# A change to a kernel

A Trainium2 kernel in Tile. Each change is traced through the code before it is run; then its result is given, and at the end why.

## The inputs

From the reference program:

~~~python
D_MODEL = 1024
BATCH = 1
SEQ = 2048
DEPTH = 2
DEC_BATCH = 8
DEC_SEQ = 8
PAST_LEN = 1024
PAGE_SIZE = 128
N_EVEN = (DEPTH + 1) // 2
N_ODD = DEPTH // 2
POOL_WIDTH = D_MODEL // 2
POOL_WINDOWS = (2, 4, 8, 16)
POOL_GROUPS = len(POOL_WINDOWS)
POOL_GROUP_DIM = POOL_WIDTH // POOL_GROUPS
POOL_BUF = max(POOL_WINDOWS) - 1
DA_HEADS = 4
DA_QK_DIM = 64
DA_V_DIM = 2 * DA_QK_DIM
DA_WIDTH = DA_HEADS * DA_V_DIM
DA_QK_WIDTH = DA_HEADS * 2 * DA_QK_DIM
ROT_DIM = DA_QK_DIM // 4
ROPE_THETA = 500000.0
Q_BLOCK = 128
GLA_HEADS = 4
GLA_K_DIM = D_MODEL // 2 // GLA_HEADS
GLA_V_DIM = D_MODEL // GLA_HEADS
GLA_GATE_RANK = 16
GLA_TAU = 16.0
GLA_CHUNK = 64
EVEN_IN = 2 * POOL_WIDTH + 2 * DA_QK_WIDTH + 2 * DA_WIDTH
EVEN_SPLITS = (POOL_WIDTH, 2 * POOL_WIDTH, 2 * POOL_WIDTH + DA_QK_WIDTH,
               2 * POOL_WIDTH + 2 * DA_QK_WIDTH, 2 * POOL_WIDTH + 2 * DA_QK_WIDTH + DA_WIDTH)
EVEN_OUT_IN = POOL_WIDTH + DA_WIDTH
ODD_OUT_IN = GLA_HEADS * GLA_V_DIM
def setup_inputs(seed: int = 0) -> dict:
    key = jax.random.key(seed)
    ks = jax.random.split(key, 24)
    def nrm(k, shape, scale=1.0):
        return jax.random.normal(k, shape, jnp.float32) * scale
    n_pages = PAST_LEN // PAGE_SIZE
    n_used = DEC_BATCH * n_pages
    n_pool = n_used + max(1, n_used // 4)
    page_table = jax.random.permutation(ks[0], n_pool)[:n_used].reshape(DEC_BATCH, n_pages).astype(jnp.int32)
    return {
        'x_prompt': nrm(ks[1], (BATCH, SEQ, D_MODEL)),
        'x_sample': nrm(ks[2], (DEC_BATCH, DEC_SEQ, D_MODEL)),
        'cache_k': nrm(ks[3], (n_pool, N_EVEN, PAGE_SIZE, DA_HEADS, 2 * DA_QK_DIM)),
        'cache_v': nrm(ks[4], (n_pool, N_EVEN, PAGE_SIZE, DA_HEADS, DA_V_DIM)),
        'state_pool': nrm(ks[5], (DEC_BATCH, N_EVEN, POOL_BUF, POOL_WIDTH)),
        'state_gla': nrm(ks[6], (DEC_BATCH, N_ODD, GLA_HEADS, GLA_K_DIM, GLA_V_DIM)),
        'page_table': page_table,
        'w_in_even': nrm(ks[7], (N_EVEN, D_MODEL, EVEN_IN), D_MODEL ** -0.5),
        'w_pool_lin': nrm(ks[8], (N_EVEN, POOL_GROUPS, POOL_GROUP_DIM, POOL_GROUP_DIM), POOL_GROUP_DIM ** -0.5),
        'pool_scale': 1.0 + nrm(ks[9], (N_EVEN, POOL_WIDTH), 0.1),
        'diff_lambda_params': nrm(ks[10], (N_EVEN, 4, DA_QK_DIM), 0.1),
        'subln_w': 1.0 + nrm(ks[11], (N_EVEN, DA_V_DIM), 0.1),
        'w_out_even': nrm(ks[12], (N_EVEN, EVEN_OUT_IN, D_MODEL), EVEN_OUT_IN ** -0.5 * DN_BETA),
        'w_in_odd': nrm(ks[13], (N_ODD, D_MODEL, ODD_IN), D_MODEL ** -0.5),
        'w_gate_a': nrm(ks[14], (N_ODD, D_MODEL, GLA_GATE_RANK), D_MODEL ** -0.5),
        'w_gate_b': nrm(ks[15], (N_ODD, GLA_GATE_RANK, GLA_HEADS * GLA_K_DIM), GLA_GATE_RANK ** -0.5),
        'b_gate': nrm(ks[16], (N_ODD, GLA_HEADS * GLA_K_DIM), 0.1),
        'gla_norm_w': 1.0 + nrm(ks[17], (N_ODD, GLA_V_DIM), 0.1),
        'w_out_odd': nrm(ks[18], (N_ODD, ODD_OUT_IN, D_MODEL), ODD_OUT_IN ** -0.5 * DN_BETA),
        'ln_g': 1.0 + nrm(ks[19], (DEPTH, D_MODEL), 0.1),
        'ln_b': nrm(ks[20], (DEPTH, D_MODEL), 0.1),
    }
def setup_inputs(seed=0):
    import zlib
    import numpy as np
    out = dict(_drawn_inputs(seed))
    spreads = {}
    factors = {'pool_scale': 3.263, 'diff_lambda_params': 3.005, 'subln_w': 3.006, 'gla_norm_w': 2.932}
    for name, (base, spread) in spreads.items():
        noise = np.random.default_rng([zlib.crc32(name.encode()), seed]).standard_normal(out[name].shape)
        drawn = base * np.exp(spread * noise) if base else spread * noise
        out[name] = jnp.asarray(drawn.astype(out[name].dtype))
    for name, factor in factors.items():
        out[name] = (out[name] * factor).astype(out[name].dtype)
    return out
~~~

## The kernel

This version passes the check below. Parts that the changes do not touch are left out, as marked.

~~~python
# ... lines 1 to 5 stand in the diff
import concourse.tile as tile
from concourse import bass_utils, mybir
from concourse.masks import make_identity
F32 = mybir.dt.float32
F32R = mybir.dt.float32r
BF16 = mybir.dt.bfloat16
I32 = mybir.dt.int32
U8 = mybir.dt.uint8
AF = mybir.ActivationFunctionType
ALU = mybir.AluOpType
AX = mybir.AxisListType
PSUM = bass.MemoryType.PSUM
DRAM = bass.MemoryType.DRAM
NP = 2048
# ... lines 20 to 22 left out
TT = [(128 * i, 128) for i in range(16)] + [(2048, 64)]
# ... lines 24 to 27 left out
QK_SCALE = 64 ** -0.5
LAM_INIT = 0.8 - 0.6 * math.exp(-0.3 * 0)
def split(nc, raw, hi, lo, eng="act", lo_eng=None):
    if eng == "act":
        h = nc.scalar.activation(hi, raw, AF.Copy)
    elif eng == "pool":
        h = nc.gpsimd.tensor_scalar(out=hi, in0=raw, scalar1=1.0, scalar2=1.0, op0=ALU.mult, op1=ALU.mult)
    else:
        h = nc.vector.tensor_copy(hi, raw)
    return h, (lo_eng or nc.vector).tensor_tensor(out=lo, in0=raw, in1=hi, op=ALU.subtract)
def mm3(nc, ps, lh, ll, rh, rl, n, first=True, last=True, **kw):
    for k in range(n):
        nc.tensor.matmul(ps, lh(k), rh(k), start=(first and k == 0), stop=False, **kw)
        nc.tensor.matmul(ps, lh(k), rl(k), start=False, stop=False, **kw)
        nc.tensor.matmul(ps, ll(k), rh(k), start=False, stop=(last and k == n - 1), **kw)
def mm2(nc, ps, lhl, rh, rl, n, first=True, last=True):
    for k in range(n):
        nc.tensor.matmul(ps, lhl(k), rh(k), start=(first and k == 0), stop=False)
        nc.tensor.matmul(ps, lhl(k), rl(k), start=False, stop=(last and k == n - 1))
def join(nc, out, tmp, p):
    nc.scalar.activation(tmp, p[64:128], AF.Copy)
    nc.vector.tensor_tensor(out=out, in0=p[0:64], in1=tmp, op=ALU.add)
class XSplit:
    def __init__(self, tc, pools, raws, src, pre):
        self.tc, self.pools, self.raws, self.src, self.pre = tc, pools, raws, src, pre
        self.hi, self.lo = {}, {}
    def place(self, c, pool=None):
        pool = pool or self.pools[c]
        for z, part in (("h", self.hi), ("l", self.lo)):
            part[c] = pool.tile([128, 8, CH[c][1]], F32R, name=f"{self.pre}{z}{c}")
    def load(self, c, pool=None, before=None):
        nc = self.tc.nc
        t0, n = CH[c]
        if c not in self.hi:
            self.place(c, pool)
        h, l = self.hi[c], self.lo[c]
        for k in range(0, 8, 2):
            if before:
                before(k)
            raw = self.raws[(k // 2) % len(self.raws)]
            r = raw.tile([128, 2, n], F32, tag="raw", name=f"{self.pre}r{c}_{k}")
            load = nc.sync.dma_start(r, self.src[k:k + 2, :, t0:t0 + n].rearrange("k p t -> p k t"))
            split(nc, r, h[:, k:k + 2, :], l[:, k:k + 2, :], "act" if k % 4 or before else "dve")
        return load
    def tok(self, t0, n):
        for c, (c0, cn) in enumerate(CH):
            if c0 <= t0 < c0 + cn:
                o = t0 - c0
                return (lambda k: self.hi[c][:, k, o:o + n]), (lambda k: self.lo[c][:, k, o:o + n])
    def both(self, t, t0, n):
        c, o = next((c, t0 - c0) for c, (c0, cn) in enumerate(CH) if c0 <= t0 < c0 + cn)
        self.tc.nc.vector.tensor_copy(t[:, :, 0:n], self.hi[c][:, :, o:o + n])
        self.tc.nc.vector.tensor_copy(t[:, :, n:2 * n], self.lo[c][:, :, o:o + n])
# ... lines 81 to 84 left out
    def tile(self, shape, dt, name, **_):
        t = self.pool.tile([128, 1024], F32, tag=self.tag, name=name)
        t = (t if dt == F32 else t.bitcast(dt))[:, :math.prod(shape[1:])]
        return t if len(shape) == 2 else t.rearrange("p (a b) -> p a b", a=shape[1])
def places(wp):
    def f(i):
        return tuple(wp.tile([128, 1024], F32R, tag=f"w{z}", name=f"w{z}{i}") for z in "hl")
    return f
PARTS = {1: ("a11", "b11"), 2: ("a12", "b21"), 3: ("s4", "b22"), 4: ("a22", "t4"), 5: ("s1", "t1"), 6: ("s2", "t2"),
         7: ("s3", "t3")}
ORDER = (1, 2, 6, 7, 4, 5, 3)
FIRST = {1: "p", 2: "q", 5: "r"}
CHAIN = {1: "p", 6: "p", 7: "p", 4: "p", 2: "q", 5: "r", 3: "r"}
PIECE = 12 * 228.0
class XParts:
    def __init__(self, tc, src, slot, pre):
        self.tc, self.src, self.slot, self.pre = tc, src, slot, pre
        self.room, self.hi, self.lo = {}, {}, {}
    def fetch(self, h, x, k, for_, queue):
        r = self.slot(f"{self.pre}{for_}{x}r{h}_{k}", 512)
# ... lines 105 to 114 stand in the diff
            return self.hi[x][:, k, :], self.lo[x][:, k, :]
        for k in range(4):
            if x[0] == "s":
                ah, al = part("a11", k)
            if x[0] == "a":
                r = self.fetch(h, x, k, "", queue)
            else:
                r = self.slot(f"{self.pre}{x}r{h}_{k}", 512)
                if x == "s4":
                    (bh, bl), (sh, sl) = part("a12", k), part("s2", k)
                    two(r, bh, ALU.subtract, sh)
                    two(r, r, ALU.subtract, sl)
                    two(r, r, ALU.add, bl)
                elif x == "s3":
                    two(r, ah, ALU.subtract, self.fetch(h, "a21", k, x, queue))
                    two(r, r, ALU.add, al)
                else:
                    two(r, self.fetch(h, "a21", k, x, queue), ALU.add, self.fetch(h, "a22", k, x, queue))
                    if x == "s2":
                        two(r, r, ALU.subtract, ah)
                        two(r, r, ALU.subtract, al)
            self.last = split(nc, r, hl[0][:, k, :], hl[1][:, k, :])
            yield
def fast(nc, X, w, fm, bank, qbank, room, sink, order=ORDER, scale=lambda j: 1.0, side=None):
# ... lines 139 to 143 left out
    def mul(m, j, wm, k):
        p, a = ps[CHAIN[m], j], PARTS[m][0]
        js = slice(128 * j, 128 * j + 128)
        xs = [(lambda _, z=z: z[a][:, k, :] if fm else z[a][:, k, js]) for z in (X.hi, X.lo)]
        ws = [(lambda _, z=z: wm[z](k)[:, js] if fm else wm[z](k)) for z in range(2)]
        l, r = (ws, xs) if fm else (xs, ws)
        mm3(nc, p, *l, *r, 1, first=(m in FIRST and k == 0), last=(k == 3), skip_group_check=True)
    def done(m, j):
        p = ps[CHAIN[m], j]
        if m in (1, 6, 7):
            t[m, j] = room({1: "t", 6: "u", 7: "v"}[m], j)
# ... lines 155 to 157 left out
        else:
            o = t[{2: 1, 5: 7, 3: 6}[m], j]
            if m == 2 and scale(j) != 1.0:
                nc.vector.scalar_tensor_tensor(out=o, in0=p, scalar=scale(j), in1=o, op0=ALU.mult, op1=ALU.add)
            else:
                nc.vector.tensor_tensor(out=o, in0=p, in1=o, op=ALU.add)
            sink({2: "11", 5: "22", 3: "12"}[m], j, o)
    for m in order:
        wm = w(PARTS[m][1])
        if side:
            side(m, wm, True)
# ... lines 169 to 177 left out
        if side:
            side(m, wm, False)
def plain(nc, X, w, bank, room, sink, scale):
    for f in "12":
        ps = {(z, j): bank(z, j, f) for z in "12" for j in range(4)}
        for i in "12":
            wm = w("b" + i + f)
            for u in (0, 2):
                first = f + i == "11" and u == 0
                for ks in ((0,), (1,)) if first else ((u, u + 1),):
                    for z in "12":
                        a = "a" + z + i
                        for j in range(4):
                            js = slice(128 * j, 128 * j + 128)
                            for k in ks:
                                mm3(nc, ps[z, j], lambda _: wm[0](k)[:, js], lambda _: wm[1](k)[:, js],
                                    lambda _: X.hi[a][:, k, :], lambda _: X.lo[a][:, k, :], 1,
                                    first=(i == "1" and k == 0), last=(i == "2" and k == 3), skip_group_check=True)
                            if i == "2" and u:
                                p = ps[z, j]
                                if (z + f, j > 0) != ("21", True):
                                    p = room({"11": "t", "12": "v", "21": "g", "22": "u"}[z + f], j)
# ... lines 200 to 203 left out
class SampleSide:
    def __init__(self, nc, x, qbank, place, slot, done, name):
        self.__dict__.update(locals())
    def mul(self, p, k0, wm, first):
        for k in range(4):
            for z in range(2):
                self.nc.tensor.matmul(p, self.x[:, k0 + k, :], wm[z](k), start=(first and k + z == 0),
# ... lines 211 to 215 left out
    def __call__(self, m, wm, before):
        if (m, before) == (1, False):
            self.p = self.qbank(f"{self.name}x")
            self.mul(self.p, 0, wm, True)
            self.e = self.place(f"{self.name}e")
# ... lines 221 to 227 left out
        elif (m, before) == (3, True):
            self.mul(self.p, 4, wm, False)
            self.nc.vector.tensor_tensor(out=self.e, in0=self.p, in1=self.e, op=ALU.add)
            self.done(1, self.sum(self.e, 1))
def differences(nc, b11, b12, b21, b22):
    nc.vector.tensor_tensor(out=b11, in0=b12, in1=b11, op=ALU.subtract)
    nc.vector.tensor_tensor(out=b12, in0=b22, in1=b12, op=ALU.subtract)
    nc.vector.tensor_tensor(out=b22, in0=b22, in1=b11, op=ALU.subtract)
    nc.vector.tensor_tensor(out=b21, in0=b21, in1=b22, op=ALU.subtract)
    return {"t2": b22, "t3": b12, "t4": b21, "t1": b11}
QUARTERS = ("b11", "b12", "b21", "b22")
class WParts:
    def __init__(self, tc, dr, src, pre, groups=3):
        self.tc, self.src, self.pre = tc, src, pre
        self.t = [{x: dr.tile([128, 2048], F32, name=f"{pre}{x}{g}") for x in ("t1", "t2", "t3", "t4")}
                  for g in range(groups)]
    def at(self, g, x):
        return self.src[g, QUARTERS.index(x)] if x[0] == "b" else self.t[g][x]
    def loader(self, W, g):
        def w(x):
            return W.tm([self.at(g, x)[:, 1024 * u:1024 * u + 1024] for u in range(2)])
        return w
    def make_wide(self, tile, groups, x):
        nc = self.tc.nc
        for i, (g, c) in enumerate((g, c) for g in groups for c in range(0, 2048, 512)):
            b = tile(f"{self.pre}n{g}_{c}")
            with ExitStack() as after:
                for ins in x if i < 2 else ():
                    after.enter_context(self.tc.issue_after(ins.ins))
                (nc.scalar if i < 2 else nc.gpsimd).dma_start(
                    b, self.src[g, :, :, c:c + 512].rearrange("q p c -> p q c"))
# ... lines 259 to 262 left out
    def make(self, pool, groups, n=256):
        nc = self.tc.nc
        for g in groups:
            for c in range(0, 2048, n):
                b = []
                with self.tc.issue_after(self.last.ins):
                    for x in QUARTERS:
                        b.append(pool.tile([128, n], F32, tag=x, name=f"{self.pre}m{x}{g}_{c}"))
                        nc.gpsimd.dma_start(b[-1], self.at(g, x)[:, c:c + n])
                for x, v in differences(nc, *b).items():
                    nc.gpsimd.dma_start(self.t[g][x][:, c:c + n], v)
                yield
class Weights:
    def __init__(self, tc, raw, place, i=0, **kw):
# ... lines 277 to 292 stand in the diff
        return self.cut(*self.unit(src))
    def cut(self, h, l):
        return (lambda k: h[:, 128 * k:128 * k + 128]), (lambda k: l[:, 128 * k:128 * k + 128])
    def tm(self, srcs):
        return self.two([self.unit(s) for s in srcs])
    def two(self, u):
        return ((lambda k: u[k // 2][0][:, 512 * (k % 2):512 * (k % 2) + 512]),
                (lambda k: u[k // 2][1][:, 512 * (k % 2):512 * (k % 2) + 512]))
def layers(tc, d):
    nc = tc.nc
    rw = dict(reuse_waits="tile")
    right, fill_banks, odd = ExitStack(), ExitStack(), ExitStack()
    dr = odd.enter_context(tc.tile_pool(name="parts", bufs=1, space=DRAM))
    with ExitStack() as left:
        raw = left.enter_context(tc.tile_pool(name="p0raw", bufs=2))
        wp = left.enter_context(tc.tile_pool(name="p0w", bufs=3))
        few = ExitStack()
        ev = few.enter_context(tc.tile_pool(name="p0e", bufs=7))
        W = Weights(tc, raw, places(wp))
        W.hi_act = True
        def slot(name, n=528, dt=F32):
            return ev.tile([128, 544], dt, tag="g", name=name)[:, :n]
        psf = fill_banks.enter_context(tc.tile_pool(name="apsf", bufs=2, space=PSUM, side="right", **rw))
        for m, j in project_even(tc, d, dr, W, slot, psf):
            if (m, j) == (7, 3):
                keep = odd.enter_context(tc.tile_pool(name="keep", bufs=2, side="right", **rw))
                A = Attention(tc, d, right, psf, keep)
                A.load_k(0, 0)
                A.minus_lambda()
                A.load_q(0, 0)
            elif (m, j) == (5, 3):
                A.room_weights()
                units = A.units([0], [1])
# ... lines 326 to 339 stand in the diff
        wp = left.enter_context(tc.tile_pool(name="aow", bufs=4, **rw))
        op = left.enter_context(tc.tile_pool(name="ao", bufs=2, **rw))
        sm = left.enter_context(tc.tile_pool(name="aosm", bufs=4, **rw))
        A.mixp = op
        O = Odd(tc, d, odd, keep, A.ident)
        def last():
            yield from A.units([2, 3], [])
            O.first_weights()
            yield from A.drain()
            A.over = True
        fill = out_attention(tc, d, A, wp, op, sm)
        weave(last(), fill, 2 * HEAD_COST, 17 * (8 * 640 + 1320.0), drain=False)
        right.close()
        O.start()
        for _ in fill:
# ... lines 355 to 358 left out
def project_even(tc, d, dr, W, slot, psf):
    nc = tc.nc
    xr, banks = ExitStack(), ExitStack()
    with ExitStack() as own:
        def room(*names, **kw):
            for x in names:
                c = xr if kw else ExitStack()
                closing[x] = c
                X.room[x] = c.enter_context(tc.tile_pool(name=f"p0{x}", bufs=1, **kw))
        X = XParts(tc, d["xT"], slot, "x")
        P = WParts(tc, dr, d["w0_q"], "p")
        closing = {}
        pad = xr.enter_context(tc.tile_pool(name="p0pad", bufs=1, side="right"))
        psc = pad.tile([128, TOP // 4], F32, name="psc")
        room("s3", "s2", "a12", "a11", side="right")
        tu = own.enter_context(tc.tile_pool(name="p0t", bufs=4))
        cst = own.enter_context(tc.tile_pool(name="p0c", bufs=1))
        comb = own.enter_context(tc.tile_pool(name="p0m", bufs=1))
        room("s4", "s1", "a22")
# ... lines 378 to 391 left out
        def place(z, j):
            return tu.tile([128, 528 if z in "tg" else 512], F32, tag=z, name=f"{z}{j}")
        def place512(z, j):
            return place(z, j)[:, :512]
        a = {x: X.make(0, x, nc.sync, {"a21": "s1"}.get(x)) for x in ("a11", "a21", "a12", "a22")}
        early = {}
        def rows(k, *xs):
            for x in xs:
                next(a[x])
        def unit(x, u, n=1):
            early.setdefault(x, []).append(W.unit(P.at(0, x)[:, 1024 * u:1024 * u + 1024], n=n,
                                                  between=lambda: rows(0, "a11", "a21")))
        unit("b11", 0, 2)
        rows(1, "a11", "a21")
        unit("b11", 1)
        for k in (2, 3):
            rows(k, "a11", "a21")
        unit("b21", 0)
        for k in range(4):
            rows(k, "a12", "a22")
        def first_weights(x):
            while len(early.setdefault(x, [])) < 2:
                unit(x, len(early[x]))
            return W.two(early.pop(x))
        def wide(name):
            wide.turn = 1 - wide.turn
            return X.room["s4"].tile([128, 4, 512], F32, tag="s4" + "hl"[wide.turn], name=name)
        wide.turn = 1
        def all_parts():
            yield from P.make_wide(wide, (1, 2), X.last)
            yield from P.make(comb, (0,))
# ... lines 423 to 428 left out
        def small():
# ... lines 430 to 434 left out
            split(nc, xr_s, x_s[:, :, :NS], x_s[:, :, NS:])
# ... lines 436 to 474 left out
        def turned(done):
            both = {}
            def f(z, o):
                later.append(lambda: rows(z, o))
            def rows(z, o):
                p = qbank(f"st{z}")
                for j in range(4):
                    nc.tensor.transpose(p[:, NS * j:NS * j + NS], o[:, 128 * j:128 * j + 128], ident[:NS, :NS])
                both[z] = slot(f"stt{z}", 4 * NS).rearrange("p (j t) -> p j t", j=4) if z else \
                    cst.tile([128, 4, NS], F32, tag="stt", name="stt0")
                nc.scalar.activation(both[z], p[:, :4 * NS].rearrange("p (j t) -> p j t", j=4), AF.Copy)
                if z:
                    done(both[0], both[1])
            return f
        def sample_queries_keys(a, b):
            rotate(4, NP, NS, a[:, 0, :], b[:, 0, :])
            for j in range(1, 4):
                e = slot(f"evs{j}", NS)
                nc.vector.tensor_scalar(out=e, in0=a[:, j, :], scalar1=QK_SCALE, scalar2=None, op0=ALU.mult)
                as_is("q", j, NP, NS, e)
                as_is("k", j, NP, NS, b[:, j, :])
        def windows(g, u, nd, name):
            a = u
            s = 1
            while s < WINDOWS[g]:
# ... lines 500 to 503 left out
                sl = (slice(None),) * (len(nd) - 1)
                lo = 2 * s - 1
                nc.vector.tensor_tensor(out=o[sl + (slice(lo, L),)], in0=a[sl + (slice(lo, L),)],
                                        in1=a[sl + (slice(lo - s, L - s),)], op=ALU.add)
# ... lines 508 to 510 left out
        def parted(g, c, n, dd):
            dh = slot(f"dh{g}_{c}", n, F32R)
            dl = slot(f"dl{g}_{c}", n, F32R)
            split(nc, dd, dh, dl)
            return dh, dl
        def linear_map(g, c, n, lin, dh, dl):
            p = qbank(f"pl{g}_{c}")[:, :n]
            mm3(nc, p, lambda k: lin[:, 0, g, :], lambda k: lin[:, 1, g, :], lambda k: dh, lambda k: dl, 1)
# ... lines 519 to 522 left out
        def pool_mix(g, c, ut, lin):
            w = WINDOWS[g]
            def windowed():
# ... lines 526 to 530 left out
                nc.vector.scalar_tensor_tensor(out=dd, in0=dd, scalar=1.0 / w, in1=ut[:, 15:527],
                                               op0=ALU.mult, op1=ALU.subtract)
                state["parts", g] = parted(g, c, 512, dd)
            def mapped():
                p = linear_map(g, c, 512, lin, *state.pop(("parts", g)))
                nc.scalar.activation(ut[:, 15:527], p, AF.Copy)
            later.append(windowed)
            if g:
                later.append(state.pop("mapped"))
            state["mapped"] = mapped
            if g == 3:
                later.append(state.pop("mapped"))
        def pooled(h, lin):
            def sink(which, j, ap):
                if which == "11":
# ... lines 546 to 552 left out
                    pool_mix(j, 2 * h, ut, lin)
                elif which == "21":
                    ut = state["g", j] = place("g", j)
# ... lines 556 to 561 left out
                    pool_mix(j, 2 * h + 1, ut, lin)
                else:
                    nc.scalar.activation(ap, ap, AF.Silu)
                    state[which, j] = ap
                    if which == "12":
                        for c, x, sg in ((2 * h + 1, "g", "22"), (2 * h, "t", "12")):
                            gated(j, 512 * c, 512, state.pop((x, j))[:, 15:527], state.pop((sg, j)))
            return sink
        def pool_place(z, j):
            t = place(z, j)
            if z != "t":
                return t
            state["t", j] = t
            return t[:, 15:527]
# ... lines 576 to 584 stand in the diff
                    dd = slot(f"dds{g}", NS)
                    nc.vector.scalar_tensor_tensor(out=dd.rearrange("p (n t) -> p n t", n=8), in0=a[:, :, 15:23],
                                                   scalar=1.0 / WINDOWS[g], in1=us[:, :, 15:23],
                                                   op0=ALU.mult, op1=ALU.subtract)
                    gated(g, NP, NS, linear_map(g, 4, NS, lin, *parted(g, 4, NS, dd)), sg[:, g, :])
            return f
        def linear():
            lin = cst.tile([128, 2, 4, 128], F32R, tag="lin", name="lin")
            lr = slot("lr", 512).rearrange("p (g e) -> p g e", g=4)
            with tc.issue_after(P.last.ins):
                nc.gpsimd.dma_start(lr, d["w_lin"].rearrange("g c e -> c g e"))
            split(nc, lr, lin[:, 0], lin[:, 1], "dve")
            return lin
        def gate_weights():
            gw = cst.tile([128, 2, 4, 128], F32, tag="lin", name="gw").rearrange("p z g e -> p (z g e)")[:, :512]
# ... lines 600 to 617 left out
        def sample_side(done, name):
            def place_(n):
                return cst.tile([128, 512], F32, tag="se", name=n)
            return SampleSide(nc, x_s, qbank, place_, slot, done, name)
        def run(gen, then=(), wait=4, every=2):
            then = iter(then)
            for i, _ in enumerate(gen):
                if later:
                    later.pop(0)()
                if i % every == 1:
                    next(parts, None)
                if i >= wait:
                    next(then, None)
        def make_all(h, *xs):
            for x in xs:
# ... lines 633 to 644 stand in the diff
                run(fast(nc, X, P.loader(W, 0), True, bank, qbank, place512, queries_keys(h),
# ... lines 646 to 654 stand in the diff
                    value(NP, NS, o) if z else gate(NP, NS, o, o, gw)
                run(fast(nc, X, P.loader(W, 2), False, bank, qbank, place512, gates_values(h, gw),
                         side=sample_side(sample_done, "sc")), next_parts())
                for _ in X.make(1, "s4", None):
                    pass
        while later:
            later.pop(0)()
        banks.close()
        pb = banks.enter_context(tc.tile_pool(name="p0pb", bufs=2, space=PSUM))
        with ExitStack() as two:
            pl = two.enter_context(tc.tile_pool(name="p0pq", bufs=2, space=PSUM))
            pa = pb
            turn[0] = 0
            def last_bank(name):
                return bank(name, (0, 0, 1, 1))
            gen = fast(nc, X, P.loader(W, 2), False, last_bank, qbank, place512, gates_values(1, gw))
# ... lines 671 to 673 left out
        for m, j in gen:
            if (m, j) == (7, 3):
                xr.close()
            elif (m, j) == (4, 3):
                closing["a22"].close()
                with tc.issue_after(state["silu"].ins):
                    nc.scalar.preload_act_table_set("natural_log_exp_and_others")
            elif (m, j) == (5, 3):
                closing["s1"].close()
            yield m, j
        closing["s4"].close()
        banks.close()
def weave(main, fill, total_main, total_fill, drain=True):
    m = f = 0.0
    for c in main:
        m += c
        while f * total_main < m * total_fill:
            x = next(fill, 1e9)
            if x is None:
                break
            f += x
    for x in fill if drain else ():
        assert x is not None
class Attention:
    def __init__(self, tc, d, ctx, psf, keep):
        nc = tc.nc
        self.tc, self.d, self.nc, self.keep = tc, d, nc, keep
        def pool(name, bufs, **kw):
            return ctx.enter_context(tc.tile_pool(name=name, bufs=bufs, reuse_waits="tile", **kw))
        self.pool, self.rp, self.late = pool, None, []
        self.raw = pool("araw", 1, side="right")
        cst = pool("acst", 1, side="right")
        self.sm = pool("asm", 4, side="right")
        self.big = pool("aq", 1, side="right")
        self.psc = pool("apsc", 2, space=PSUM, side="right")
# ... lines 709 to 717 left out
        nc.gpsimd.affine_select(out=self.mask, in_=self.mask, pattern=[[-1, 128]], compare_op=ALU.is_ge,
                                fill=-3.0e38, base=0, channel_multiplier=1)
    def minus_lambda(self):
        self.nlam = neg_lambda(self.tc, self.keep, self.sm, self.raw, self.d)
    def room_weights(self):
        self.e = [self.pool(f"ae{i}", 1, side="right") for i in range(4)]
    def room_values(self):
        self.ptp = self.pool("aptp", 1, space=PSUM)
        self.pso = self.pool("apso", 1, space=PSUM)
        self.vts = [self.pool("avt0", 1, side="right")]
        self.at = self.pool("aat", 3, side="right")
    def room_results(self):
        self.rp = self.pool("arp", 2, side="right")
        self.e.insert(0, self.pool("ae4", 1, side="right"))
        self.vts.append(self.pool("avt1", 1, side="right"))
        for x in self.late:
            self.load_gate(*x)
# ... lines 735 to 740 left out
    def load_kv(self, h, kc):
        self.load_k(h, kc)
        self.load_v(h, kc)
    def load_v(self, h, kc):
        if kc == 0:
            self.vt[h] = self.vts[h % 2].tile([128, 16, 128], F32, tag="vt", name=f"vt{h}")
        self.nc.sync.dma_start(self.vt[h][:, 4 * kc:4 * kc + 4, :],
                               self.d["v0"][512 * kc:512 * kc + 512, 128 * h:128 * h + 128]
                               .rearrange("(c p) e -> p c e", p=128))
    def load_k(self, h, kc):
# ... lines 751 to 753 left out
        ks = slice(512 * kc, 512 * kc + 512)
        r = self.keep.tile([128, 1024], F32, tag="raw", name=f"kr{h}_{kc}").rearrange("p (c k) -> p c k", c=2)
        for z in range(2):
            nc.sync.dma_start(r[64 * z:64 * z + 64], d["k0"][2 * h:2 * h + 2, :, ks].rearrange("m d t -> d m t"))
        first = h == 0 and kc == 0
        for c in range(2):
            hi = self.kst[h][c]
# ... lines 761 to 781 left out
    def scores(self, t, h):
# ... lines 783 to 793 left out
        for c in range(2):
# ... lines 795 to 827 left out
            if c == 1:
                s1, s2 = s[:, 0, 0:1], s[:, 1, 0:1]
                c2 = sm.tile([128, 2], F32, tag="c2", name=f"c2{t}_{h}", bufs=6)[:, 0:1]
                nc.vector.reciprocal(out=c2, in_=s2)
                nc.vector.scalar_tensor_tensor(out=c2, in0=s1, scalar=self.nlam, in1=c2, op0=ALU.mult, op1=ALU.mult)
                nc.vector.scalar_tensor_tensor(out=es[0][:, :nk], in0=es[1][:, :nk], scalar=c2, in1=es[0][:, :nk],
                                               op0=ALU.mult, op1=ALU.add)
                self.e.append(places[1])
                self.cur = (es[0], s1, places[0])
            yield 2 * min(npc, 2) * max(w, 256) / 2.4
    def pv(self, t, h, a, s1, place):
# ... lines 839 to 847 left out
        for k0 in range(0, n, 4):
# ... lines 849 to 860 left out
            if k0 + 4 >= n:
                self.e.append(place)
# ... lines 863 to 875 left out
        nc.gpsimd.tensor_scalar(out=s1q[:, q:q + 1], in0=s1, scalar1=1.0, scalar2=1.0, op0=ALU.mult, op1=ALU.mult)
# ... lines 877 to 885 left out
        if q == 1 and h < 2:
            rs = slice(128 * (t - 1), 128 * t + 128)
# ... lines 888 to 891 left out
    def units(self, heads, after):
        for t in range(16):
            for h in heads:
# ... lines 895 to 903 left out
                for c in self.scores(t, h):
                    yield c
                    c = next(old, None) if old else None
                    if c is not None:
                        yield c
                if old:
                    yield from old
                self.pend.append(self.pv(t, h, *self.cur))
    def drain(self):
        for p in self.pend:
            yield from p
        self.pend = []
HEAD_COST = 76000.0
def out_mm(nc, tile_, name, n, mh, ml, w, sink):
    for z in range(2):
        zs = slice(512 * z, 512 * z + 512)
        p = tile_(f"{name}_{z}")
        for k in range(4):
            if n == 128:
                mm3(nc, p, lambda _: mh[:, k, :n], lambda _: ml[:, k, :n],
                    lambda _: w[k][0][:, zs], lambda _: w[k][1][:, zs], 1, first=(k == 0), last=(k == 3))
            else:
                mm2(nc, p, lambda _: mh[:, k, :], lambda _: w[k][0][:, zs], lambda _: w[k][1][:, zs], 1,
                    first=(k == 0), last=(k == 3))
            if k < 3:
                yield 640
        sink(z, zs, p)
        yield 640
# ... lines 932 to 946 stand in the diff
        else:
            ml = mh[:, :, n:]
        split(nc, r, mh[:, :, :n], ml[:, :, :n], *(("act",) if i < 3 else ("pool", nc.gpsimd)))
        def sink(z, zs, p):
            nc.vector.scalar_tensor_tensor(out=x[z], in0=x[z], scalar=ALPHA, in1=p[:n], op0=ALU.mult, op1=ALU.add)
            if i == 16:
                nc.vector.tensor_tensor(out=x[z], in0=x[z], in1=p[n:], op=ALU.add)
            nc.gpsimd.dma_start(d["z0"][t0:t0 + n, zs], x[z])
        yield from out_mm(nc, A.fill_tile, f"zp{i}", n, mh, ml, w, sink)
def out_attention(tc, d, A, wp, op, sm):
    nc = tc.nc
    ident = A.ident
    W = Weights(tc, op, places(wp), 100, tag="oz", bufs=3)
    w = []
    for k in range(4):
        w.append(W.unit(d["w0_out"][4 + k]))
# ... lines 963 to 968 left out
    def load(i):
        t0, n = TT[i]
        c = 512 if i == 16 else 256
        mt = op.tile([128, 512], F32, tag="om", name=f"om{i}", bufs=4)
        nc.sync.dma_start(mt[:n, :c], d["mixa"][t0:t0 + n, :c])
        z = op.tile([128, 1024], F32, tag="oz", name=f"oz{i}", bufs=3)[:n]
        nc.sync.dma_start(z, d["z0"][t0:t0 + n, :])
        return mt, mt[:n, :c], z
    def tile_(i, mt, m, z):
        t0, n = TT[i]
        c = m.shape[1]
        tp = A.fill_tile(f"otp{i}")
        for k in range(4):
            src = m[:, 128 * k:128 * k + 128] if 128 * k < c else A.mix[i // 2, k][:, i % 2, :]
            nc.tensor.transpose(tp[:, 128 * k:128 * k + n], src, ident[:n, :n])
# ... lines 984 to 987 left out
        nc.vector.tensor_tensor(out=ml[:, :, :n], in0=tv, in1=mh[:, :, :n], op=ALU.subtract)
        yield 440
        ln = LayerNorm(tc, mt.bitcast(BF16)[:n], sm, z, 1.0, g[:n], b[:n], f"o0_{i}")
        yield from out_mm(nc, A.fill_tile, f"op{i}", n, mh, ml, w, ln.add)
        ln.finish(d["y0"][t0:t0 + n, :], i in (14, 15))
        zs[i] = z
    def turn(i):
        t0, n = TT[i]
        z = zs.pop(i)
        for q in range(2):
            tp = A.fill_tile(f"oyp{i}_{q}")
# ... lines 999 to 1006 left out
    ahead = load(order[0])
    for j, i in enumerate(order):
        while A.done < min((i | 1) + 1, 15) if i < 16 else not A.over:
            yield None
        now, ahead = ahead, load(order[j + 1]) if j < 16 else None
        yield from tile_(i, *now)
        if j:
            yield from turn(order[j - 1])
    yield from turn(order[-1])
class LayerNorm:
# ... lines 1017 to 1019 left out
    def add(self, i, cols, p):
        n = self.z.shape[0]
        if n < 128:
            nc = self.tc.nc
            nc.vector.scalar_tensor_tensor(out=self.z[:, cols], in0=self.z[:, cols], scalar=self.alpha, in1=p[n:],
                                           op0=ALU.mult, op1=ALU.add)
            nc.vector.scalar_tensor_tensor(out=self.z[:, cols], in0=self.z[:, cols], scalar=1.0, in1=p[:n],
                                           op0=ALU.mult, op1=ALU.add, accum_out=self.s[:, i:i + 1])
            return
        self.tc.nc.vector.scalar_tensor_tensor(out=self.z[:, cols], in0=self.z[:, cols], scalar=self.alpha, in1=p,
                                               op0=ALU.mult, op1=ALU.add, accum_out=self.s[:, i:i + 1])
    def finish(self, to, urgent=False):
        nc, z, s = self.tc.nc, self.z, self.s
        n = z.shape[0]
        nc.vector.tensor_scalar(out=s[:, 3:4], in0=s[:, 0:1], scalar1=s[:, 1:2], scalar2=-1.0 / 1024,
                                op0=ALU.add, op1=ALU.mult)
        nc.scalar.activation(self.junk, z, AF.Square, bias=s[:, 3:4], accum_out=s[:, 4:5])
        nc.vector.tensor_scalar(out=s[:, 5:6], in0=s[:, 4:5], scalar1=1.0 / 1024, scalar2=EPS, op0=ALU.mult, op1=ALU.add)
        rsqrt(self.tc, self.sm, s[:, 5:6], self.name)
        if urgent:
            for q in range(2):
                zs = slice(512 * q, 512 * q + 512)
                nc.vector.scalar_tensor_tensor(out=z[:, zs], in0=z[:, zs], scalar=s[:, 3:4], in1=self.g[:, zs],
                                               op0=ALU.add, op1=ALU.mult)
                nc.vector.scalar_tensor_tensor(out=z[:, zs], in0=z[:, zs], scalar=s[:, 5:6], in1=self.b[:, zs],
                                               op0=ALU.mult, op1=ALU.add)
# ... lines 1046 to 1053 left out
class Odd:
    def __init__(self, tc, d, ctx, keep, ident):
        self.tc, self.d, self.ctx, self.ident = tc, d, ctx, ident
        self.raw = Ring(keep, "raw")
        self.place = lambda i: (lambda t: (t[:, :1024], t[:, 1024:]))(
            keep.tile([128, 2048], F32R, tag=f"kst{i % 2}", name=f"wk{i}"))
        self.W = Weights(tc, self.raw, self.place, 200)
    def pool(self, ctx, name, bufs, **kw):
        return ctx.enter_context(self.tc.tile_pool(name=name, bufs=bufs, reuse_waits="tile", **kw))
# ... lines 1063 to 1068 left out
        self.X = XSplit(self.tc, {}, [self.raw, self.raw, rq], self.d["y0T"], "y")
# ... lines 1070 to 1074 left out
    def run(self):
# ... lines 1076 to 1083 left out
        def slot(name, n=512, dt=F32):
            return ev.tile([128, 512], dt, tag="g", name=name)[:, :n]
# ... lines 1086 to 1090 left out
        W = Weights(tc, self.raw, places(gw), 300)
# ... lines 1092 to 1106 left out
        W.place = self.place
# ... lines 1108 to 1117 left out
def project_odd(tc, d, O, cst, xp, slot, ident, steep):
    nc = tc.nc
    raw, W, X, ps = O.raw, O.W, O.X, O.ps
# ... lines 1121 to 1123 left out
    def fm_pair(ws, b, chunks=range(5)):
        for c in chunks:
            t0, n = CH[c]
            for j in range(2):
                p = ps.tile([128, 512], F32, tag="mm", name=f"qm{b}_{c}_{j}")[:, :n]
                for k in range(0, 8, 2):
                    mm3(nc, p, lambda i: ws[j][0](k + i), lambda i: ws[j][1](k + i),
                        lambda i: X.hi[c][:, k + i, :], lambda i: X.lo[c][:, k + i, :], 2,
                        first=(k == 0), last=(k == 6))
# ... lines 1133 to 1145 left out
    gr = raw.tile([128, 1024], F32, tag="raw", name="gar")[:, :128].rearrange("p (k r) -> p k r", k=8)
# ... lines 1147 to 1149 left out
    for i in range(3):
        hi = ga[:, :, 32 * i:32 * i + 16]
        nc.vector.tensor_copy(hi, gr)
        nc.vector.tensor_tensor(out=ga[:, :, 32 * i + 16:32 * i + 32], in0=gr, in1=hi, op=ALU.subtract)
    br = raw.tile([128, 1024], F32, tag="raw", name="gbr")[:, :512]
# ... lines 1155 to 1167 left out
        for c, (t0, n) in enumerate(CH):
# ... lines 1169 to 1205 left out
        for _ in pair:
# ... lines 1207 to 1209 left out
    def tokens(g, wh, wl, nw, tiles):
        cs = slice(512 * (g % 2), 512 * (g % 2) + 512)
        for group in tiles:
            p = {i: ps.tile([128, 512], F32, tag="mm", name=f"vt{g}_{i}") for i in group}
            for k in range(0, 8, 2):
                for i in group:
                    if i < 16:
                        xh, xl = X.tok(*TT[i])
                        mm3(nc, p[i], lambda j: xh(k + j), lambda j: xl(k + j), lambda j: wh(k + j),
                            lambda j: wl(k + j), 2, first=(k == 0), last=(k == 6))
                    else:
                        mm2(nc, p[i], lambda j: x_s(k + j), lambda j: wh(k + j), lambda j: wl(k + j), 2,
                            first=(k == 0), last=(k == 6))
# ... lines 1223 to 1244 left out
        for _ in tokens(g, wh, wl, nw, [[i] for i in range(12 if g == 3 else 17)]):
# ... lines 1246 to 1256 left out
        for i, (t0, n) in enumerate(TT):
# ... lines 1258 to 1284 left out
class Gla:
    first = ("cb1", "k1", "q1")
# ... lines 1287 to 1298 left out
        mi = raw.tile([128, 1024], I32, tag="raw", name="gmi")[:, :256]
# ... lines 1300 to 1310 left out
    def load(self, i, keys):
        nc, d = self.tc.nc, self.d
        t0, n = TT[i]
        r = self.R.setdefault(i, {})
        for key in keys:
            if key in self.first:
                r[key] = self.get(key)[:, :4 * n].rearrange("p (h t) -> p h t", h=4)
                nc.sync.dma_start(r[key], d[key][:, :, t0:t0 + n].rearrange("h p t -> p h t"))
            elif key == "att":
                r[key] = self.get("atts" if i == 16 else "att")
                nc.sync.dma_start(r[key], d["att1"][i, :n, :, :n])
            else:
                r[key] = self.get(key) if key == "v1" else self.io.tile([128, 1024], F32, tag=key, name=f"g{key}{i}")[:n]
                nc.sync.dma_start(r[key], d[key][t0:t0 + n, :])
# ... lines 1325 to 1374 left out
    def run_in(self, ctx, fast):
        tc, d, ident, w, R, load = self.tc, self.d, self.ident, self.w, self.R, self.load
# ... lines 1377 to 1379 left out
        def pool(name, bufs, **kw):
            return ctx.enter_context(tc.tile_pool(name=u + name, bufs=bufs, **rw, **kw))
# ... lines 1382 to 1391 left out
        first = self.first if fast else self.first + ("att",)
# ... lines 1393 to 1531 left out
        def out(i, r):
# ... lines 1533 to 1535 left out
            for a in range(2):
# ... lines 1537 to 1540 left out
                ml.append(wk.tile([128, 4, 128], F32R, tag="ml", name=f"gml{i}_{a}", bufs=3) if i < 16 else t[:, :, n:])
                for k in range(4):
                    src = m[:, 512 * a + 128 * k:512 * a + 128 * k + 128] if i < 16 else \
# ... lines 1544 to 1573 left out
        side = samples(R[16])
        for _ in prepare(0):
            pass
        def fill(i):
# ... lines 1578 to 1597 left out
        for _ in side:
            pass
        for _ in out(16, R[16]):
            pass
        for _ in out(15, R[15]):
# ... lines 1603 to 1646 left out
        live = None
# ... lines 1648 to 1696 left out
        at = pool.tile([128, 2, 512], F32, tag="sat", name=f"sat{n}", bufs=1)
# ... lines 1698 to 1765 left out
    live = c < 2
# ... lines 1767 to 1881 left out
def build(nc, arrays):
# ... lines 1883 to 1887 left out
    with tile.TileContext(nc, schedule_with_timeline_sim=True) as tc:
        with tc.tile_pool(name="scratch", bufs=1, space=DRAM) as dr:
# ... lines 1890 to 1908 left out
~~~

## The check

Each version is built for the chip and then run in the instruction-level simulator with its race detector on. The run must end, and the outputs must be finite and agree with the reference within bounds. A version can fail by a data race, a semaphore race, a deadlock, NaN or inf, wrong values, a read of memory that it has not written, or a refusal by the build. The simulator fills memory that was never written with NaN and refuses most reads of bytes that still belong to an earlier tile. Tile gives a tile its slot at its first write; tiles of one tag take their slots in the order in which the code first writes them, while other ready work may be reordered; a deadlock over slots is found when the kernel is built. The race detector takes semaphore waits and drains, with what follows from them, as order. Queue order serves between TensorE's matmuls and transposes, except in the row-tile case below; on another engine it does not order a compute instruction's write after an earlier compute instruction's read, whatever the distance. It also counts as data races, when nothing orders them, two engines on one PSUM bank and 32-partition quadrant, reads included; two matmuls from different row tiles of one tiling mode into one bank and quadrant; and two Pool instructions in which different Q7 cores both read or both write the same 16 partitions, the cores being counted from each operand's start partition. A wait on an engine's compute instruction covers its earlier compute instructions. Most reads of SBUF or PSUM bytes last written under another tensor's name are refused, padding included.

## Change 1, to the kernel above

~~~diff
--- before.py
+++ after.py
@@ -1,5 +1,6 @@
 import math
 from contextlib import ExitStack
+from itertools import islice
 import numpy as np
 import concourse.bacc as bacc
 import concourse.bass as bass
@@ -105,10 +106,27 @@
         t0 = 1024 * h + 512 * (x[1] == "2")
         self.last_load = queue.dma_start(r, self.src[k + 4 * (x[2] == "2"), :, t0:t0 + 512])
         return r
+    def sums(self, h):
+        nc = self.tc.nc
+        for x, y, op, z in (("s3", "a11", ALU.subtract, "a21"), ("s1", "a21", ALU.add, "a22"),
+                            ("s2", "s1", ALU.subtract, "a11"), ("s4", "a12", ALU.subtract, "s2")):
+            if x == "s1":
+                self.hi[x], self.lo[x] = self.hi["a21"], self.lo["a21"]
+            else:
+                self.hi[x], self.lo[x] = self.new(h, x)
+            for k in range(4):
+                (yh, yl), (zh, zl), (xh, xl) = ((self.hi[a][:, k, :], self.lo[a][:, k, :]) for a in (y, z, x))
+                r = self.slot(f"{self.pre}{x}r{h}_{k}", 512)
+                for i, o, j in ((yh, op, zh), (r, op, zl), (r, ALU.add, yl)):
+                    nc.vector.tensor_tensor(out=r, in0=i, in1=j, op=o)
+                split(nc, r, xh, xl)
+                yield x, k
+    def new(self, h, x, place=None):
+        return [self.room[place or x].tile([128, 4, 512], F32R, tag=(place or x) + z, name=f"{self.pre}{x}{z}{h}")
+                for z in "hl"]
     def make(self, h, x, queue, place=None):
         nc = self.tc.nc
-        self.hi[x], self.lo[x] = hl = [self.room[place or x].tile([128, 4, 512], F32R, tag=(place or x) + z,
-                                                                name=f"{self.pre}{x}{z}{h}") for z in "hl"]
+        self.hi[x], self.lo[x] = hl = self.new(h, x, place)
         def two(o, x, op, y):
             nc.vector.tensor_tensor(out=o, in0=x, in1=y, op=op)
         def part(x, k):
@@ -277,16 +295,18 @@
         self.tc, self.raw, self.place, self.i = tc, raw, place, i
         self.kw = kw or dict(tag="raw")
         self.hi_act = False
-    def unit(self, src, lo_eng=None, n=1, between=None):
+    def unit(self, src, lo_eng=None, n=1, between=None, r=None):
         nc = self.tc.nc
         self.i += 1
-        r = self.raw.tile([128, 1024], F32, name=f"wr{self.i}", **self.kw)
+        if not r:
+            w = self.raw.tile([128, 1024], F32, name=f"wr{self.i}", **self.kw)
+            r = [w[:, 1024 // n * i:1024 // n * (i + 1)] for i in range(n)]
         h, l = self.place(self.i)
-        for i in range(n):
-            s = slice(1024 // n * i, 1024 // n * (i + 1))
-            nc.sync.dma_start(r[:, s], src[:, s])
-            split(nc, r[:, s], h[:, s], l[:, s], "act" if self.i % 2 or self.hi_act else "dve", lo_eng)
-            if i < n - 1:
+        for i, x in enumerate(r):
+            s = slice(1024 // len(r) * i, 1024 // len(r) * (i + 1))
+            nc.sync.dma_start(x, src[:, s])
+            split(nc, x, h[:, s], l[:, s], "act" if self.i % 2 or self.hi_act else "dve", lo_eng)
+            if between and i < n - 1:
                 between()
         return h, l
     def fm(self, src):
@@ -326,14 +346,16 @@
             elif m == 3 and j % 2:
                 next(units)
         A.room_values()
-        A.load_v(0, 0)
-        A.room_results()
         few.close()
         ev = left.enter_context(tc.tile_pool(name="p0e2", bufs=10, **rw))
         wp = [wp] * 3 + [left.enter_context(tc.tile_pool(name="p0w4", bufs=1))]
         W.place = lambda i: places(wp.pop())(i)
         W.hi_act = False
-        weave(units, out_pool(tc, d, A, W, slot), HEAD_COST, 17 * 8 * 640)
+        fill = out_pool(tc, d, A, W, slot)
+        next(fill)
+        A.load_v(0, 0)
+        A.room_results()
+        weave(units, fill, HEAD_COST, 17 * 8 * 640)
     with tc.tile_pool(name="as", bufs=2, **rw) as sp:
         weave(A.units([1], [2, 3]), Sample(tc, d, sp, A).gen(), HEAD_COST, 8 * 10300.0)
     with ExitStack() as left:
@@ -576,9 +598,10 @@
         def sample_pool(lin):
             def f(u, sg):
                 nc.scalar.activation(sg, sg, AF.Silu)
-                for g in range(4):
-                    us = slot(f"us{g}", 184).rearrange("p (n t) -> p n t", n=8)
+                past = [slot(f"us{g}", 184).rearrange("p (n t) -> p n t", n=8) for g in range(4)]
+                for g, us in enumerate(past):
                     nc.gpsimd.dma_start(us[:, :, 0:15], d["state_pool"][g])
+                for g, us in enumerate(past):
                     nc.vector.tensor_copy(us[:, :, 15:23], u[:, g, :].rearrange("p (n t) -> p n t", n=8))
                     nc.gpsimd.dma_start(d["newpool_s"][g], us[:, :, 8:23])
                     a = windows(g, us, (128, 8, 23), "s")
@@ -633,12 +656,16 @@
                 yield from X.make(h, x, nc.gpsimd)
         def next_parts():
             yield from make_all(1, *(PARTS[m][0] for m in ORDER[:-1]))
-        lin = None
+        lin, sums = None, X.sums(0)
         def first_parts():
             nonlocal lin
             small()
             lin = linear()
-            yield from make_all(0, "s2", "s3")
+            for x in islice(sums, 4):
+                yield x
+            yield from ("",) * 16
+            for x in sums:
+                yield x
         for h in range(2):
             if h:
                 lin = linear()
@@ -646,9 +673,9 @@
                          scale=lambda j: QK_SCALE if j else 1.0, side=sample_side(turned(sample_queries_keys), "sa")))
             else:
                 run(plain(nc, X, first_weights, plain_bank, place512, queries_keys(h),
-                          lambda j: QK_SCALE if j else 1.0), first_parts(), wait=16, every=4)
+                          lambda j: QK_SCALE if j else 1.0), first_parts(), wait=8, every=4)
             run(fast(nc, X, P.loader(W, 1), True, bank, qbank, pool_place, pooled(h, lin),
-                     side=sample_side(turned(sample_pool(lin)), "sb") if h else None), () if h else make_all(0, "s1", "s4"))
+                     side=sample_side(turned(sample_pool(lin)), "sb") if h else None), () if h else sums)
             gw = gate_weights()
             if h == 0:
                 def sample_done(z, o):
@@ -932,15 +959,20 @@
 def out_pool(tc, d, A, W, slot):
     nc = tc.nc
     w = []
-    for k in range(4):
-        w.append(W.unit(d["w0_out"][k]))
-        yield 100
-    for i, (t0, n) in enumerate(TT):
+    def load(i):
+        t0, n = TT[i]
         r = slot(f"zr{i}", 512).rearrange("p (g t) -> p g t", g=4)[:, :, :n]
         nc.sync.dma_start(r, d["mixp"][:, :, t0:t0 + n].rearrange("g p t -> p g t"))
         x = [slot(f"zx{i}_{z}", 512)[:n] for z in range(2)]
         for z in range(2):
             nc.sync.dma_start(x[z], d["x"][t0:t0 + n, 512 * z:512 * z + 512])
+        return r, x
+    first = load(0)
+    for k in range(4):
+        w.append(W.unit(d["w0_out"][k], r=[slot(f"wr{k}_{z}", 512) for z in range(2)] if k > 1 else None))
+    yield 0
+    for i, (t0, n) in enumerate(TT):
+        r, x = load(i) if i else first
         mh = slot(f"zh{i}", 512, F32R).rearrange("p (g t) -> p g t", g=4)
         if i < 16:
             ml = slot(f"zl{i}", 512, F32R).rearrange("p (g t) -> p g t", g=4)
~~~

### Trace

1. Hunks in order.
- Import of `islice`.
- `XParts.sums` and `new`: s3, s1, s2, s4 built from the split parts on chip. s1 is written into the a21 tiles (tags `s1h`, `s1l`). One `slot` per row (tag `g`, 7 bufs).
- `Weights.unit`: optional list `r` of raw pieces.
- `layers`: `out_pool` starts before `load_v` and `room_results`, after `few.close()`.
- `sample_pool`: four `us` slots are loaded before any is used.
- `first_parts`: four `sums` rows, 16 blanks, then the rest. `wait` goes from 16 to 8, and the remaining `sums` go to the next `run`.
- `out_pool`: `load(i)`, first load hoisted, weights 2 and 3 read through slots, a single `yield 0`.

2. Arithmetic of `sums`. The three operations are `(yh, op, zh), (r, op, zl), (r, ALU.add, yl)`, so r = y op z over the hi and lo parts.
- s3 = a11 − a21, s1 = a21 + a22, s2 = s1 − a11, s4 = a12 − s2. These are the formulas of `make`: its s2 is a21 + a22 − a11 and its s4 is a12 − s2.
- Where a21 was raw, it is now hi + lo; the lo part carries the remainder of the raw value, so the change is of rounding size.
- For s1, xh is yh itself. All reads of row k go into r before `split(nc, r, xh, xl)` writes it, and split reads only r and xh. Values agree.

3. Are all source rows written before s3? a11, a21, a12 and a22 are advanced by `rows` for k = 0 to 3 (k = 0 of a11 and a21 through `between`) before `plain` runs. In `unit`, n=2 gives two pieces, and `if between and i < n - 1` calls it once, as before. Written.

4. Does writing s1 into a21 come after `plain` last reads a21? Tile orders by code order, so the position in the trace decides. `plain` reads a21 for z = 2, i = 1, in both f = 1 and f = 2. Its last reading pass is therefore f = 2, i = 1, u = 2.
- The yield of `plain` lies in lines left out. In the passing code the eight rows of s2 and s3 came at trips 16 to 23, and the following `fast` reads `X.hi["s2"]` at m = 6 without continuing that generator; so there are at least 24 trips.
- There are nine (f, i, u, ks) passes: five for f = 1, four for f = 2. One yield per z gives 18, too few. One per two j gives 4 × 9 = 36. One per j gives 72.

5. With 36 trips: f = 1 covers 0 to 19, and f = 2, i = 1 covers 20 to 27. `first_parts` starts at trip 8.
- s3 is at 8 to 11, the 16 blanks at 12 to 27, s1 at 28 to 31, s2 at 32 to 35.
- The last a21 matmul precedes the yield of trip 27, and s1 row 0 is traced at 28. The ACT and DVE writes then wait on the matmuls as a write after reads of one tile. The later readers get s1.
- s4 falls to trips 4 to 7 of the next `fast`, ahead of m = 3 at trip 24, and s2 is complete ahead of m = 6 at trip 8. This explains passing `sums` on.
- With 72 trips, s1 would land in f = 1 and f = 2 would multiply s1 as a21, giving wrong values. The printed lines do not exclude this, but the blank count and the handing on of `sums` fit 36 exactly.

6. Python state of `islice(sums, 4)`: it takes four items and does not pull a fifth, so s1's aliasing starts only at the fifth pull. `first_parts` and the later `run` share one generator and the first is no longer pulled. Consistent.

7. The s4 room is also used by `wide` (tags `s4h`, `s4l`, one buf). Do wide tiles come after s4 in code order and block? `make_wide` has 2 × 4 = 8 pieces. The loop pulls `parts` at trips 1, 5, … 33 of `plain`, nine times, if a piece is one yield (that line is left out). All eight pieces precede trip 4 of the next run. Tag order is safe on that count.

8. Does the h = 1 `make(1, "s1")` still get its slot? The a21 tile is released after all its accessors, the m = 5 matmuls of h = 0's third product included. `next_parts` reaches s1 at trip 24, after m = 5 at 20 to 23. The tile is free by then.

9. `linear()` and `small()` now run at trip 8. `P.last` must exist: pulls at trips 1 and 5 precede it. The line setting it is left out; `linear` itself needs only one store made.

10. Slots in `sample_pool`: 7 bufs of `g`. Held are `stt1` (sg) and us0 to us3: five. For g = 0 one window output and `dds0` make seven. After the last read of us0 and the window, us1 to us3, sg and dds0 remain, five; `dh`, `dl` make seven.
- For g = 1: us1 to us3, sg, two window outputs, then dds: seven at most, and the first window output is free once the second is written.
- Earlier `later` items run first in FIFO order, so pending dh and dl of `pool_mix` are mapped before `rows` for z = 1. For g = 2 and 3 fewer us remain. It fits, without spare.
- Columns: 0:15 by DMA, 15:23 by copy, all written before `windows` reads them; the store of 8:23 follows both.

11. `out_pool` slots: `p0e2` has 10 bufs, and the closure `slot` sees the rebound `ev` before `next(fill)`. Load 0 takes three, wr2 and wr3 four: seven. Each tile i later takes five (zr, zx×2, zh, zl). The wr slots are freed by their splits.
- Weights 0 and 1 use `raw`. Pops of `wp` give the single-buffer pool once and the three-buffer pool three times; no weight tile is displaced.
- Each of the two pieces is 512 wide, `1024 // len(r)`, matching h and l columns.

12. Order in `layers`: `project_even` is exhausted, so `mixp` and `v0` writes are already in the code before `load(0)` and `load_v`. `vts[0]` is opened in `room_values`. The set of pools open at the end is the same as before, and left and right sides stack separately. `yield 0` satisfies `weave`, which only rejects None.

13. Other users of `unit`: with r absent, `w[:, 0:1024]` is one piece and the same DMA and split result. No operand changes engine, and no PSUM access is new.

14. Weighing: the riskiest new access is the in-place write of s1 over a21. The counted trips (28 after 27) with the 16 blanks close it, subject to the unseen yield. Next are the seven slots of `sample_pool`, which just fit. No certain fault was found, so the forecast is that the version passes.

Verdict before the run: it passes the check (chance of passing: 77 in 100).

### Result

The version passed the check. It also gave the right result on a Trainium2 chip.

## Why change 1 passed

A near version deadlocked:

~~~text
DeadlockException: Deadlock detected!
Tile pn2_1536_784 (needed by I-785, InstDMACopy from kernel.py::274) is waiting for a slot of tag 's4l' of pool 'p0s4' (bufs=1); all of that tag's slots are held by xs4l0_765.
Tile xs2h1_2053 (needed by I-2063, InstActivation from kernel.py::32) is waiting for a slot of tag 's2h' of pool 'p0s2' (bufs=1); all of that tag's slots are held by xs2h0_668.
If the tiles on a line above must be live at the same time, raise bufs= for their tag or give some of them another tag.
  line 1923, in kernel: build(nc, arrays)
  line 1915, in build: with tile.TileContext(nc, schedule_with_timeline_sim=True) as tc:
~~~

From that version to this one:

~~~diff
--- before.py
+++ after.py
@@ -1,4 +1,5 @@
 import math
 from contextlib import ExitStack
+from itertools import islice
 import numpy as np
 import concourse.bacc as bacc
@@ -661,5 +662,9 @@
             small()
             lin = linear()
-            yield from sums
+            for x in islice(sums, 4):
+                yield x
+            yield from ("",) * 16
+            for x in sums:
+                yield x
         for h in range(2):
             if h:
@@ -669,5 +674,5 @@
             else:
                 run(plain(nc, X, first_weights, plain_bank, place512, queries_keys(h),
-                          lambda j: QK_SCALE if j else 1.0), first_parts(), wait=16, every=4)
+                          lambda j: QK_SCALE if j else 1.0), first_parts(), wait=8, every=4)
             run(fast(nc, X, P.loader(W, 1), True, bank, qbank, pool_place, pooled(h, lin),
                      side=sample_side(turned(sample_pool(lin)), "sb") if h else None), () if h else sums)
~~~

The tightest place is the `s4` room. `wide` tiles and the s4 parts share tags `s4h` and `s4l`, and the message gives bufs=1. First writes follow code order, so all eight wide pieces must precede the s4 parts.

`run` pulls `parts` at trips 1, 5, …, so the eighth piece comes at trip 29 (one piece per pull; that yield is left out). The near version pulled `sums` from trip 16: s3 at 16, s1 at 20, s2 at 24, s4 at 28. So `xs4l0` took the slot one trip before `pn2_1536`, as the message shows.

The first half's parts also serve `P.loader(W, 2)`. Likely the cycle closes there: `xs4l0` is held until the group 2 product, whose differences need `pn2_1536`. `xs2h1` waits behind `xs2h0` for the same product.

Here `yield from ("",) * 16` with `wait=8` puts s4 at the 29th pull, no earlier than trip 36, hence after the piece at 29.

The same blanks keep s1, which is written into a21's tiles, at trip 28. On 36 trips the last a21 reads are at 27. The near version would have begun that write at 20, among those reads; wrong values likely, not run.

The slot rules come from the check and the message.

The trace in hindsight. Step 7 decided it: eight pieces by trip 29, s4 later. Steps 4 and 5 close the a21 reuse. Step 4 draws its "at least 24 trips" from s2, but `make_all(0, "s2", "s3")` wrote s2 at trips 16 to 19; it is s3, at 20 to 23 and read at m = 7, that requires 24.

Step 11, "Each tile i later takes five": tile 16 takes four, since `ml = mh[:, :, n:]`. Step 12, "`yield 0` satisfies `weave`": that 0 is taken by `next(fill)` and never reaches `weave`.

Steps 4, 5, 7 and 9 rested on left-out lines. The pass rules out 72 trips, where s1 at 28 would precede a21 reads at 44 to 47 and 52 to 55; 36 is consistent. The near message fits one piece per pull. The pass also settles step 10's seven-slot fit, whose window and gating lines are partly left out.

To carry over. When a generator's steps are interleaved with another's and both take tiles of one single-buffer tag, count the trips of each first write: the tile held longest must come after every short-lived tile its own release depends on. Where new data overwrite a live tile, count the last old read too.
